# A change to a kernel

A Trainium2 kernel in Tile. Each change is traced through the code before it is run; then its result is given, and at the end why.

## The inputs

From the reference program:

~~~python
D_MODEL = 1024
BATCH = 1
SEQ = 512
DEPTH = 2
MIX_WIDTH = D_MODEL
GDN_WIDTH = MIX_WIDTH // 2
GDN_HEAD_DIM = 128
GDN_HEADS = GDN_WIDTH // GDN_HEAD_DIM
CONV_K = 4
CHUNK = 64
S5_WIDTH = MIX_WIDTH - GDN_WIDTH
S5_GROUP = 16
S5_GROUPS = S5_WIDTH // S5_GROUP
S5_STATE = 64
D_FF = ((8 * D_MODEL // 3 + 127) // 128) * 128
N_MOD = 9
PROJ_WIDTH = 4 * GDN_WIDTH + 2 * GDN_HEADS + S5_WIDTH
EPS = 1e-6
kernel_name = "hybrid_gdn_s5_macaron_block"
~~~

The reference program's inputs, by name, type and shape:

~~~text
x: float32 [1, 512, 1024]
c: float32 [1, 1024]
w_mod: float32 [2, 1024, 9216]
b_mod: float32 [2, 9216]
ff1_norm_pre: float32 [2, 1024]
ff1_norm_post: float32 [2, 1024]
ff1_w_in: float32 [2, 1024, 5632]
ff1_w_out: float32 [2, 2816, 1024]
mix_norm_pre: float32 [2, 1024]
mix_norm_post: float32 [2, 1024]
mix_w_in: float32 [2, 1024, 2568]
conv_w: float32 [2, 4, 1536]
a_log: float32 [2, 4]
dt_bias: float32 [2, 4]
gdn_norm_w: float32 [2, 128]
s5_a_re: float32 [2, 32, 64]
s5_a_im: float32 [2, 32, 64]
s5_log_dt: float32 [2, 32]
s5_b_re: float32 [2, 32, 64, 16]
s5_b_im: float32 [2, 32, 64, 16]
s5_c_re: float32 [2, 32, 16, 64]
s5_c_im: float32 [2, 32, 16, 64]
s5_d: float32 [2, 32, 16]
s5_w_glu: float32 [2, 512, 512]
mix_w_out: float32 [2, 1024, 1024]
ff2_norm_pre: float32 [2, 1024]
ff2_norm_post: float32 [2, 1024]
ff2_w_in: float32 [2, 1024, 5632]
ff2_w_out: float32 [2, 2816, 1024]
~~~

## The kernel

This version passes the check below. Parts that the changes do not touch are left out, as marked.

~~~python
from contextlib import ExitStack
import concourse.bass as bass
import concourse.tile as tile
from concourse import mybir
from concourse._compat import with_exitstack
F32 = mybir.dt.float32
F32R = mybir.dt.float32r
I32 = mybir.dt.int32
AF = mybir.ActivationFunctionType
ALU = mybir.AluOpType
PSUM = bass.MemoryType.PSUM
DRAM = bass.MemoryType.DRAM
SYNC = mybir.DependencyInfo(mybir.DependencyClass.Sync, mybir.DependencyReason.DATA)
P = 128
T = 512
HT = 256
KD = 8
NF = 22
PASSES = ((0, 7), (7, 14), (14, 22))
UFF = 2 * NF + NF
UMIX = 20 + 2 + 8
ULAYER = 2 * UFF + UMIX
EPS = 1e-6
ROUND = 12582912.0
MASKED = -1048576.0
BASE = 8
NSLOT = 67
NHALF = 6
NSQ = 4
NSMALL = {1: 12, 2: 8, 4: 14, 8: 8, 32: 8, 128: 8}
V_NORM = 0
V_BMOD = 48
V_CONV = 120
V_GNW = 168
V_DTB = 169
V_ALOG = 185
NVEC = 201
S_ARE, S_AIM, S_LDT, S_D = 0, 16, 32, 48
S_BRE, S_BIM, S_CRE, S_CIM = 0, 64, 128, 192
C_ID, C_ONE, C_TRI, C_SUF, C_NEG = 0, 128, 256, 384, 512
C_SH = 640
C_BD = 1024
C_BS = 1152
C_LV = 1280
NLV = 4
C_GM = C_LV + 128 * NLV
C_E = C_GM + 2
NCST = C_E + 8
@with_exitstack
def trunk(ctx: ExitStack, tc: tile.TileContext, xT, c, wmod, wun, vecs, wab, s5p, cst_d, out, depth=2):
    nc = tc.nc
    PE, ACT, DVE, POOL = nc.tensor, nc.scalar, nc.vector, nc.gpsimd
    const = ctx.enter_context(tc.tile_pool(name="const", bufs=1))
    big = ctx.enter_context(tc.tile_pool(name="big", bufs=1))
    vec_p = ctx.enter_context(tc.tile_pool(name="vec", bufs=2))
    ar_p = ctx.enter_context(tc.tile_pool(name="arena", bufs=NSLOT))
    hf_p = ctx.enter_context(tc.tile_pool(name="half", bufs=NHALF))
    sq_p = ctx.enter_context(tc.tile_pool(name="sq", bufs=NSQ))
    raw_p = ctx.enter_context(tc.tile_pool(name="raw", bufs=4))
    sm_p = ctx.enter_context(tc.tile_pool(name="small", bufs=4))
    pw_p = ctx.enter_context(tc.tile_pool(name="prep", bufs=1))
    ps_mm = ctx.enter_context(tc.tile_pool(name="psmm", bufs=4, space=PSUM))
    ps_bg = ctx.enter_context(tc.tile_pool(name="psbg", bufs=4, space=PSUM))
    dr_p = ctx.enter_context(tc.tile_pool(name="dram", bufs=1, space=DRAM))
    def slot(name, dt=F32):
        return ar_p.tile([P, T], dt, tag="ar", name=name)
    def small(n, name):
        return sm_p.tile([P, n], F32, tag=f"s{n}", name=name, bufs=NSMALL[n])
    def mmps(name):
        return ps_mm.tile([P, T], F32, tag="mm", name=name)
    def bgps(name):
        return ps_bg.tile([P, T], F32, tag="bg", name=name)
    def q4(t):
        return t.rearrange("p (c i) -> p c i", c=4)
    def col(t, n):
        return t.rearrange("p (a b) -> p a b", b=1).to_broadcast([P, t.shape[1], n])
    def rep(t, n):
        return t.rearrange("p (a b) -> p a b", a=1).to_broadcast([P, n, t.shape[1]])
    x = big.tile([P, KD, T], F32, name="x")
    cst = const.tile([P, NCST], F32, name="cst")
    crow = raw_p.tile([P, 1024], F32, tag="raw", name="crow")
    nc.sync.dma_start(out=crow[0:1], in_=c)
    nc.sync.dma_start(out=cst[:, :2 * P], in_=cst_d[:, :2 * P])
    for k in range(KD):
        nc.sync.dma_start(out=x[:, k], in_=xT[:, k])
    nc.scalar.dma_start(out=cst[:, 2 * P:], in_=cst_d[:, 2 * P:])
    ident = cst[:, C_ID:C_ID + P]
    ones = cst[:, C_ONE:C_ONE + P]
    tri = cst[:, C_TRI:C_TRI + P]
    suf = cst[:, C_SUF:C_SUF + P]
    cb = const.tile([P, 1024], F32, name="cb")
    for i in range(2):
        ps = bgps(f"cb{i}")
        PE.matmul(ps, ones[0:1], crow[0:1, i * T:i * T + T], start=True, stop=True)
        ACT.activation(cb[:, i * T:i * T + T], ps, AF.Silu)
    identr = const.tile([P, P], F32R, name="identr")
    POOL.tensor_copy(identr, ident)
    negr = const.tile([P, T], F32R, name="negr")
    POOL.tensor_copy(q4(negr), rep(cst[:, C_NEG:C_NEG + P], 4))
    junk = const.tile([P, P], F32, name="junk")
    vec = {}
    mod = {}
    def load_vec(l):
        vec[l] = vec_p.tile([P, NVEC], F32, tag="vec", name=f"vec{l}")
        nc.scalar.dma_start(out=vec[l], in_=vecs[l])
        mod[l] = vec_p.tile([P, 72], F32, tag="mod", name=f"mod{l}")
    def gen_mod(l, tiles):
        for n in tiles:
            w = raw_p.tile([P, 1024], F32, tag="raw", name=f"wm{l}_{n}")
            nc.sync.dma_start(out=w, in_=wmod[l, n])
            m = small(1, f"ma{l}_{n}")
            DVE.scalar_tensor_tensor(w, w, 1.0, cb, op0=ALU.mult, op1=ALU.mult, accum_out=m)
            DVE.tensor_tensor(mod[l][:, n:n + 1], m, vec[l][:, V_BMOD + n:V_BMOD + n + 1], op=ALU.add)
            yield
    def modvec(l, i):
        return mod[l][:, 8 * i:8 * i + 8]
    def scale_pre(l, s):
        A = vec_p.tile([P, 8], F32, tag="A", name=f"A{l}_{s}")
        DVE.scalar_tensor_tensor(A, modvec(l, 3 * s + 1), 1.0, vec[l][:, V_NORM + 16 * s:V_NORM + 16 * s + 8],
                                 op0=ALU.add, op1=ALU.mult)
        return A
    def scale_post(l, s):
        G = vec_p.tile([P, 8], F32, tag="G", name=f"G{l}_{s}")
        DVE.scalar_tensor_tensor(G, modvec(l, 3 * s + 2), 1.0 if s == 1 else 0.5,
                                 vec[l][:, V_NORM + 16 * s + 8:V_NORM + 16 * s + 16], op0=ALU.mult, op1=ALU.mult)
        return G
    bg = []
    def tick(n=1):
        for _ in range(n):
            while bg:
                try:
                    next(bg[0])
                    break
                except StopIteration:
                    bg.pop(0)
    def both(*gs):
        gs = list(gs)
        while gs:
            for g in list(gs):
                try:
                    next(g)
                except StopIteration:
                    gs.remove(g)
            yield
    def drain():
        while bg:
            tick()
    class Weights:
        def __init__(self):
            self.i = self.p = 0
            self.q = {}
        def prep(self):
            l, n = divmod(self.p, ULAYER)
            raw = raw_p.tile([P, 1024], F32, tag="raw", name=f"w{l}_{n}")
# ... lines 155 to 165 left out
            self.p += 1
        def prefetch(self, n):
            for _ in range(n):
                if self.p < depth * ULAYER:
                    self.prep()
        def get(self, look):
            while self.p < min(depth * ULAYER, self.i + 1 + look):
                self.prep()
            self.i += 1
            return self.q.pop(self.i - 1)
    W = Weights()
    def mm3(ps, w, j, h, sl, start, stop, shared=False):
        hi, lo = [t[j // 4][:, j % 4 * P:j % 4 * P + P] for t in w]
        PE.matmul(ps, hi, h[0][:, sl], start=start, stop=False, skip_group_check=shared)
        PE.matmul(ps, hi, h[1][:, sl], start=False, stop=False, skip_group_check=shared)
        PE.matmul(ps, lo, h[0][:, sl], start=False, stop=stop, skip_group_check=shared)
    def rsqrt(v, name):
        n = v.shape[1]
        y, t = small(n, name + "y"), small(n, name + "t")
        yi = y.bitcast(I32)
        DVE.tensor_scalar(yi, v.bitcast(I32), 1, None, op0=ALU.logical_shift_right)
        DVE.tensor_scalar(yi, yi, -1.0, float(0x5f3759df), op0=ALU.mult, op1=ALU.add)
        for _ in range(3):
            DVE.tensor_tensor(t, y, y, op=ALU.mult)
            DVE.scalar_tensor_tensor(t, t, -0.5, v, op0=ALU.mult, op1=ALU.mult)
            DVE.scalar_tensor_tensor(y, t, 1.5, y, op0=ALU.add, op1=ALU.mult)
        return y
    HALF = (slice(0, HT), slice(HT, T))
    FULL = slice(0, T)
    def half(name):
        return hf_p.tile([P, HT], F32, tag="hf", name=name)
    def sqhalf(name):
        return sq_p.tile([P, HT], F32, tag="sq", name=name)
    def rms_rows(acc, sl, name):
        n = (sl.stop - sl.start) // P
        ps = bgps(name + "s")
        for j in range(n):
            for i, a in enumerate(acc):
                PE.matmul(ps[:, j:j + 1], a[:, sl.start + j * P:sl.start + j * P + P], ones[:, 0:1],
                          start=i == 0, stop=i == len(acc) - 1)
        v = small(n, name + "v")
        DVE.tensor_scalar(v, ps[:, :n], 1.0 / 1024, EPS, op0=ALU.mult, op1=ALU.add)
        r = rsqrt(v, name)
        ps = bgps(name + "b")
        for j in range(n):
            PE.matmul(ps[:, j * P:j * P + P], r[:, j:j + 1].to_broadcast([P, P]), ident, start=True, stop=True)
        return ps
    def new_h(name):
        return [(slot(f"{name}h{k}", F32R), slot(f"{name}l{k}", F32R)) for k in range(KD)]
    def modulate(h, k, sl, rows, A, sh, name):
        n = sl.stop - sl.start
        t = (half if n == HT else slot)(f"{name}n{k}")
        DVE.scalar_tensor_tensor(t, x[:, k, sl], A, rows[:, :n], op0=ALU.mult, op1=ALU.mult)
        hi, lo = h[k][0][:, sl], h[k][1][:, sl]
        if k % 2:
            ACT.activation(t, t, AF.Identity, bias=sh)
            ACT.copy(hi, t)
            POOL.tensor_tensor(lo, t, hi.bitcast(F32), op=ALU.subtract)
        else:
            ACT.activation(hi, t, AF.Identity, bias=sh)
            DVE.scalar_tensor_tensor(lo, t, sh, hi.bitcast(F32), op0=ALU.add, op1=ALU.subtract)
    class Out:
        def __init__(self, l, s, name, part):
            self.l, self.s, self.name = l, s, name
            self.G = scale_post(l, s)
            self.acc = [slot(f"{name}acc{i}") for i in range(2)]
            self.last = l == depth - 1 and s == 2
            self.part = part is not None
            self.y = part if self.part else [slot(f"{name}y{d}") for d in range(KD)]
            self.h = None
        def add(self, d, sl, ps):
            n = sl.stop - sl.start
            y = self.y[d][:, sl]
            if self.part:
                DVE.tensor_tensor(y, y, ps[:, :n], op=ALU.add)
            else:
                ACT.copy(y, ps[:, :n])
            a = self.acc[d % 2][:, sl]
            if d < 2:
                ACT.activation(a, y, AF.Square)
            else:
                sq = (sqhalf if n == HT else slot)(f"{self.name}s{d}")
                ACT.activation(sq, y, AF.Square)
                (DVE if d == KD - 1 else POOL).tensor_tensor(a, a, sq, op=ALU.add)
            ACT.activation(y, y, AF.Copy, scale=self.G[:, d:d + 1])
        def finish(self, sl):
            nm = f"{self.name}{sl.start}"
            if not self.last and self.h is None:
                l, s = (self.l, self.s + 1) if self.s < 2 else (self.l + 1, 0)
                self.xacc = [slot(f"{self.name}xa{i}") for i in range(2)]
                self.h = new_h(self.name + "h")
                self.A, self.sh = scale_pre(l, s), modvec(l, 3 * s)
            rows = rms_rows(self.acc, sl, nm + "p")
            for k in range(KD):
                y = self.y[k][:, sl]
                DVE.tensor_tensor(y, y, rows[:, :HT], op=ALU.mult)
                e1, e2 = (DVE, POOL) if k % 2 else (POOL, DVE)
                e1.tensor_tensor(x[:, k, sl], x[:, k, sl], y, op=ALU.add)
                if self.last:
                    nc.sync.dma_start(out=out[:, k, sl], in_=x[:, k, sl])
                    continue
                a = self.xacc[k % 2][:, sl]
                if k < 2:
                    ACT.activation(a, x[:, k, sl], AF.Square)
                else:
                    sq = sqhalf(f"{nm}q{k}")
                    ACT.activation(sq, x[:, k, sl], AF.Square)
                    e2.tensor_tensor(a, a, sq, op=ALU.add)
            if self.last:
                return
            rows = rms_rows(self.xacc, sl, nm + "q")
            for k in range(KD):
                modulate(self.h, k, sl, rows, self.A[:, k:k + 1], self.sh[:, k:k + 1], nm)
    def tail(o, nk, k_of, at):
        for i, sl in enumerate(HALF):
            for d in range(KD):
                ps, ks = at(d, i)
                off = sl.start if ps is not None else 0
                if ps is None:
                    ps = mmps(f"{o.name}d{d}")
                for n, kk in enumerate(ks):
                    mm3(ps[:, off:off + HT], hold_w[d], kk, k_of[kk], sl, n == 0 and len(ks) == nk, n == len(ks) - 1,
                        shared=len(ks) < nk)
                o.add(d, sl, ps[:, off:off + HT])
            if i == 0:
                W.prefetch(4)
                with tc.high_priority(400):
                    o.finish(sl)
            else:
                W.prefetch(2)
                with tc.high_priority(200):
                    o.finish(sl)
        hold_w.clear()
    hold_w = {}
    LOOK = 4
    def ff(l, s, h):
        name = f"f{l}{s}"
        part = [None] * KD
        def getw(look=LOOK, ticks=None):
            w = W.get(look)
            tick((2 if W.i % 4 == 0 else 1) if ticks is None else ticks)
            return w
        def evac(j, sl, pg, pu, g):
            n = sl.stop - sl.start
            sg = (half if n == HT else slot)(f"{name}sg{j}")
            ACT.activation(sg, pg[:, :n], AF.Silu)
            DVE.tensor_tensor(sg, sg, pu[:, :n], op=ALU.mult)
            ACT.copy(g[0][:, sl], sg)
            DVE.tensor_tensor(g[1][:, sl], sg, g[0].bitcast(F32)[:, sl], op=ALU.subtract)
        g = {}
        def newg(j):
            g[j] = (slot(f"{name}gh{j}", F32R), slot(f"{name}gl{j}", F32R))
        for p, (j0, j1) in enumerate(PASSES):
            nk = j1 - j0
            js = list(range(j0, j1))
            if p == 0 and l == 0 and s == 0:
                pp = [mmps(f"{name}i{i}") for i in range(4)] + [bgps(f"{name}i{i}") for i in range(4, 6)]
                for k in range(KD):
                    startup_h(h, k)
                    for m in range(6):
                        i = k * 6 + m
                        if i % 8 == 0:
                            w = getw(1, 0)
                        mm3(pp[m], w, i % 8, h[k], FULL, k == 0, k == KD - 1)
                for j in range(3):
                    newg(j)
                    evac(j, FULL, pp[2 * j], pp[2 * j + 1], g[j])
                js = js[3:]
            elif p == 0:
# ... lines 335 to 371 left out
            else:
                o = Out(l, s, name + "o", part)
                def at(d, i):
                    if i == 0:
                        hold_w[d] = getw(min(2, KD - 1 - d), 0)
                    return None, range(nk)
                tail(o, nk, gl, at)
        return o.h
    def gen_prep(l):
        sp = pw_p.tile([P, 64], F32, tag="sp", name=f"sp{l}")
        nc.scalar.dma_start(out=sp, in_=s5p[l, :, 0:64])
        def tiny(nm):
            return pw_p.tile([P, 16], F32, tag="t" + nm, name=f"t{nm}{l}")
        def mul(o, a, b):
            DVE.tensor_tensor(o, a, b, op=ALU.mult)
        def add(o, a, b):
            DVE.tensor_tensor(o, a, b, op=ALU.add)
        def sub(o, a, b):
            DVE.tensor_tensor(o, a, b, op=ALU.subtract)
        def ts(o, a, s1, s2, o0, o1):
            DVE.tensor_scalar(o, a, s1, s2, op0=o0, op1=o1)
        t1, t2 = tiny("1"), tiny("2")
        def cm(nm, ar, ai, br, bi):
            orr, oi = tiny(nm + "r"), tiny(nm + "i")
            mul(t1, ar, br)
            mul(t2, ai, bi)
            sub(orr, t1, t2)
            mul(t1, ar, bi)
            mul(t2, ai, br)
            add(oi, t1, t2)
            return orr, oi
# ... lines 403 to 412 left out
        DVE.tensor_scalar(kq, kq, ROUND, None, op0=ALU.subtract)
# ... lines 414 to 421 left out
        DVE.scalar_tensor_tensor(s, s, 1.0, r, op0=ALU.add, op1=ALU.mult)
# ... lines 423 to 426 left out
        DVE.tensor_scalar(c2, c2, 1.0, None, op0=ALU.add)
# ... lines 428 to 441 left out
        r4 = vec_p.tile([P, 16], F32, tag="r4", name=f"r4{l}")
# ... lines 443 to 466 left out
        dram = dr_p.tile([4, P, 7 * T], F32, tag=f"s5d{l}", name=f"s5d{l}")
        s5d[l] = dram
        gm = cst[:, C_GM:C_GM + 2]
        def pmul(o, a, b):
            POOL.tensor_tensor(o, a, b, op=ALU.mult)
        for ch in range(4):
            qs = slice(4 * ch, 4 * ch + 4)
            def a3(v):
                return v[:, qs].rearrange("p (q a b) -> p q a b", a=1, b=1).to_broadcast([P, 4, 2, 16])
            def a2(v):
                return col(v[:, qs], 16)
            def part_h(off):
                return bc[:, off:off + 64].rearrange("p (q h) -> p q h", h=16)
            def at(v, t):
                return v.rearrange("p (q g t h) -> p t q g h", q=4, g=2, t=4)[:, t]
            def gmask(o, v):
                pmul(o, v.rearrange("p q (a h) -> p q a h", a=1).to_broadcast([P, 4, 2, 16]),
                     gm.rearrange("p (a g b) -> p a g b", a=1, b=1).to_broadcast([P, 4, 2, 16]))
            nm = f"pr{l}{ch}"
            bc = pw_p.tile([P, 256], F32, tag="bc", name=nm + "bc")
            nc.scalar.dma_start(out=bc, in_=s5p[l, :, 64 + 256 * ch:320 + 256 * ch])
            k1 = pw_p.tile([P, P], F32, tag="k1", name=nm + "k1")
            k2 = pw_p.tile([P, P], F32, tag="k2", name=nm + "k2")
# ... lines 490 to 493 left out
            def step(o_r, o_i, i_r, i_i, m_r, m_i):
                pmul(w1, i_r, m_r)
                pmul(w2, i_i, m_i)
                POOL.tensor_tensor(o_r, w1, w2, op=ALU.subtract)
                pmul(w1, i_r, m_i)
                pmul(w2, i_i, m_r)
                POOL.tensor_tensor(o_i, w1, w2, op=ALU.add)
# ... lines 501 to 519 left out
            c0r = pw_p.tile([P, P], F32, tag="c0r", name=nm + "c0r")
            c0n = pw_p.tile([P, P], F32, tag="c0n", name=nm + "c0n")
# ... lines 522 to 529 left out
            gs = pw_p.tile([P, P], F32, tag="gs", name=nm + "gs")
            ACT.copy(gs, ps[:, :P])
            ps = bgps(nm + "sh")
# ... lines 533 to 574 left out
    def gen_s5(l, utc, res, nm0):
        for ch in range(4):
# ... lines 577 to 579 left out
            def table(i):
                t = slot(nm + f"tb{i}")
                nc.scalar.dma_start(out=t, in_=s5d[l][ch, :, i * T:i * T + T])
                return t
# ... lines 584 to 587 left out
            U = slot(nm + "U")
# ... lines 589 to 643 left out
    def gen_head(l, hd, qkv, gates, zs, yk, nm):
# ... lines 645 to 648 left out
        be = beta[:, hs]
        def tr(src, n):
            ps = bgps(nm + n)
            for c in range(4):
                PE.transpose(q4(ps)[:, c], q4(src)[:, c], ident)
            return ps
# ... lines 655 to 664 left out
        DVE.tensor_scalar(ss, ss, EPS, None, op0=ALU.add)
# ... lines 666 to 670 left out
        POOL.tensor_tensor(q4(kb), q4(kh), col(be, P), op=ALU.mult)
# ... lines 672 to 674 left out
        pg = bgps(nm + "pg")
        PE.matmul(pg, suf, trig, start=True, stop=False)
        PE.matmul(pg, identr, negr, start=False, stop=True)
# ... lines 678 to 685 left out
        U = slot(nm + "U")
        DVE.tensor_tensor(U, pu, dec, op=ALU.mult)
# ... lines 688 to 696 left out
        at = slot(nm + "at")
        DVE.tensor_tensor(at, pa, dec, op=ALU.mult)
        yield
        xb, xs = small(4 * BASE, nm + "xb"), small(4 * BASE, nm + "xs")
# ... lines 701 to 708 left out
        X = slot(nm + "X0")
# ... lines 710 to 717 left out
        for lv in range(NLV):
# ... lines 719 to 734 left out
            X = Xn
# ... lines 736 to 744 left out
        ACT.activation(kc, pk, AF.Copy, scale=-1.0)
        o = slot(nm + "o")
        om = small(4, nm + "om")
        S = None
        yield
        for c in range(4):
# ... lines 751 to 773 left out
            S = Sn
            yield
        sq, mv = small(4, nm + "sq"), small(4, nm + "mv")
        DVE.tensor_scalar(sq, r8[:, 0:4], float(P) ** -0.5, None, op0=ALU.mult)
        DVE.tensor_tensor(mv, sq, sq, op=ALU.mult)
        DVE.tensor_tensor(mv, mv, om, op=ALU.mult)
        DVE.tensor_scalar(mv, mv, 1.0 / P, EPS, op0=ALU.mult, op1=ALU.add)
        rr = rsqrt(mv, nm + "rr")
        DVE.tensor_tensor(sq, sq, rr, op=ALU.mult)
        POOL.tensor_tensor(q4(o), q4(o), col(sq, P), op=ALU.mult)
# ... lines 784 to 790 left out
        DVE.tensor_tensor(yl, y, yh.bitcast(F32), op=ALU.subtract)
        yk[hd] = (yh, yl)
    def mixer(l, h):
        name = f"m{l}"
        v = vec[l]
        def conv(src, m):
            o = slot(f"{name}c{m}")
            w = [v[:, V_CONV + 4 * m + j:V_CONV + 4 * m + j + 1] for j in range(4)]
            ACT.activation(o, src, AF.Copy, scale=w[3])
            for s in (1, 2, 3):
                DVE.scalar_tensor_tensor(o[:, s:], src[:, :T - s], w[3 - s], o[:, s:], op0=ALU.mult, op1=ALU.add)
            ACT.activation(o, o, AF.Silu)
            return o
        wab_f = pw_p.tile([P, 64], F32, tag="wabf", name=name + "wabf")
        nc.scalar.dma_start(out=wab_f, in_=wab[l])
        wab_h = pw_p.tile([P, 64], F32R, tag="wabh", name=name + "wabh")
        wab_l = pw_p.tile([P, 64], F32R, tag="wabl", name=name + "wabl")
        DVE.tensor_copy(wab_h, wab_f)
        DVE.tensor_tensor(wab_l, wab_f, wab_h.bitcast(F32), op=ALU.subtract)
        qkv = {}
        ws = [W.get(6 - i) for i in range(6)]
        raws = [slot(f"{name}r{i}") for i in range(6)]
        for sl in HALF:
# ... lines 814 to 823 left out
        ps = mmps(name + "ab")
# ... lines 825 to 831 left out
        ps = bgps(name + "abt")
# ... lines 833 to 835 left out
        def gate(nm, n=16):
            gt[nm] = pw_p.tile([P, n], F32, tag="g" + nm, name=f"{name}g{nm}")
            return gt[nm]
# ... lines 839 to 842 left out
        beta, xg, ax, e1, w1, d1, na, g = [gate(n) for n in ("be", "xg", "ax", "e1", "w1", "d1", "na", "g")]
        ACT.activation(hc(beta), ab3[:, :, 0:4], AF.Exp, scale=-1.0)
        DVE.tensor_scalar(beta, beta, 1.0, None, op0=ALU.add)
# ... lines 846 to 848 left out
        ACT.activation(e1, ax, AF.Exp, scale=-1.0)
        ACT.activation(na, v[:, V_ALOG:V_ALOG + 16], AF.Exp)
        DVE.tensor_scalar(w1, e1, 1.0, None, op0=ALU.add)
        DVE.tensor_scalar(d1, w1, -1.0, None, op0=ALU.add)
        DVE.tensor_tensor(d1, e1, d1, op=ALU.subtract)
        ACT.activation(w1, w1, AF.Ln)
        DVE.tensor_tensor(w1, w1, d1, op=ALU.add)
        DVE.scalar_tensor_tensor(w1, xg, 0.0, w1, op0=ALU.max, op1=ALU.add)
        DVE.scalar_tensor_tensor(g, w1, -1.0, na, op0=ALU.mult, op1=ALU.mult)
        ps = bgps(name + "gc")
# ... lines 859 to 862 left out
        yk = [None] * KD
# ... lines 864 to 867 left out
        s5 = gen_s5(l, utc, s5y, f"{name}s")
        def main1():
            wu = [W.get(LOOK - i) for i in range(4)]
            tt = [slot(f"{name}utc{ch}") for ch in range(4)]
            for t in range(4):
                pu = mmps(f"{name}u{t}")
                for k in range(KD):
                    hi, lo = wu[k // 2][0][k % 2], wu[k // 2][1][k % 2]
                    ht = [hh[:, t:T:4] for hh in h[k]]
                    PE.matmul(pu, ht[0], hi, start=k == 0, stop=False)
                    PE.matmul(pu, ht[1], hi, start=False, stop=False)
                    PE.matmul(pu, ht[0], lo, start=False, stop=k == KD - 1)
                    if k % 2:
                        yield
                for ch in range(4):
                    ACT.copy(tt[ch].rearrange("p (a t h) -> p t a h", a=8, t=4)[:, t],
                             q4(pu)[:, ch].rearrange("p (a h) -> p a h", a=8))
            utc[:] = tt
            for hd in (2, 3):
                for i in range(3):
                    w = W.get(LOOK)
                    ps = mmps(f"{name}p{hd}{i}")
                    for k in range(KD):
                        mm3(ps, w, k, h[k], FULL, k == 0, k == KD - 1)
                        if k % 2:
                            yield
                    qkv[hd, i] = conv(ps, 4 * i + hd)
        pso = {}
        def main2():
            for hd in range(4):
                w = W.get(LOOK)
                ps = mmps(f"{name}z{hd}")
                for k in range(KD):
                    mm3(ps, w, k, h[k], FULL, k == 0, k == KD - 1)
                    if k % 2:
                        yield
                z = slot(f"{name}z{hd}")
                ACT.activation(z, ps, AF.Silu)
                zs[hd] = z
            while None in s5y:
                yield
            for d in range(4):
                if d % 2 == 0:
                    w = W.get(LOOK)
                ps = mmps(f"{name}gl{d}")
                for k in range(4):
                    mm3(ps, w, 4 * (d % 2) + k, s5y[k][1:], FULL, k == 0, k == 3)
                    if k % 2:
                        yield
                sg = slot(f"{name}sg{d}")
                ACT.activation(sg, ps, AF.Sigmoid)
                y, yh, yl = sg, slot(f"{name}syh{d}", F32R), slot(f"{name}syl{d}", F32R)
                DVE.tensor_tensor(y, sg, s5y[d][0], op=ALU.mult)
                ACT.copy(yh, y)
                DVE.tensor_tensor(yl, y, yh.bitcast(F32), op=ALU.subtract)
                yk[4 + d] = (yh, yl)
            s5y.clear()
            while yk[0] is None or yk[1] is None:
                yield
            for d in range(4):
                hold_w[d] = W.get(LOOK)
                pso[d] = mmps(f"{name}od{d}")
                for i, k in enumerate((4, 5, 6, 7, 0, 1)):
                    mm3(pso[d], hold_w[d], k, yk[k], FULL, i == 0, i == 5)
                    if i % 2:
                        yield
        mk = lambda hd: gen_head(l, hd, qkv, gates, zs, yk, f"{name}h{hd}")
        m1, m2 = main1(), main2()
        active = [mk(0), mk(1), s5]
        m = m1
        started = 2
        done = object()
        while active or m is not None:
            for c in list(active):
                for _ in range(2 if c is s5 else 1):
                    if c in active and next(c, done) is done:
                        active.remove(c)
            if m is not None and next(m, done) is done:
                m = m2 if m is m1 else None
            while started < 4 and (started, 2) in qkv and sum(c is not s5 for c in active) < 2:
# ... lines 948 to 950 left out
        def at(d, i):
            if d not in hold_w:
                hold_w[d] = W.get(min(2, KD - 1 - d))
            return (pso[d], (2, 3)) if d < 4 else (None, range(KD))
        tail(o, KD, yk, at)
        return o.h
    def startup_h(h, k):
        for i in (1, 0):
            for _ in gen_mod(0, [8 * i + k]):
                pass
        A = small(1, f"A0_{k}")
        DVE.scalar_tensor_tensor(A, mod[0][:, 8 + k:9 + k], 1.0, vec[0][:, V_NORM + k:V_NORM + k + 1],
                                 op0=ALU.add, op1=ALU.mult)
        modulate(h, k, FULL, first["rows"], A, mod[0][:, k:k + 1], "x0")
    first = {}
    load_vec(0)
    h = new_h("h0")
    xacc = [slot(f"xa0{i}") for i in range(2)]
    for k in range(KD):
        a = xacc[k % 2]
        if k < 2:
            ACT.activation(a, x[:, k], AF.Square)
        else:
            sq = slot(f"x0q{k}")
            ACT.activation(sq, x[:, k], AF.Square)
            (POOL if k % 2 else DVE).tensor_tensor(a, a, sq, op=ALU.add)
    first["rows"] = rms_rows(xacc, FULL, "x0")
    for l in range(depth):
        if l == 0:
            bg.append(both(gen_mod(0, range(16, 72)), gen_prep(0)))
        else:
            bg.append(gen_mod(l, range(32, 72)))
# ... lines 983 to 985 left out
        if l + 1 < depth:
            load_vec(l + 1)
            bg.append(both(gen_mod(l + 1, range(32)), gen_prep(l + 1)))
        h = ff(l, 2, h)
        drain()
def _cols(w, n):
    return w.reshape(-1, n, 128).transpose(0, 2, 1)
def pack(inp):
    import numpy as np
    f = {k: np.asarray(v) for k, v in inp.items()}
    L = f["w_mod"].shape[0]
# ... lines 997 to 1000 left out
    def mt(w, m):
        return w[:, m * P:(m + 1) * P].reshape(KD, P, P).transpose(1, 0, 2).reshape(P, 1024)
    def tiles(w, order):
        t = [w[k * P:(k + 1) * P, d * P:(d + 1) * P] for d, k in order]
        return [np.concatenate(t[i:i + 8], axis=1) for i in range(0, len(t), 8)]
    def ffu(wi, wo, head=False):
        u = []
        if head:
            c = np.concatenate([wi[:, m * P:(m + 1) * P] for j in range(3) for m in (j, NF + j)], axis=1)
            u += tiles(c, [(m, k) for k in range(KD) for m in range(6)])
        for j0, j1 in PASSES:
            for j in range(3 if head and j0 == 0 else j0, j1):
                u += [mt(wi, j), mt(wi, NF + j)]
            u += tiles(wo, [(d, k) for d in range(KD) for k in range(j0, j1)])
        return u
# ... lines 1016 to 1031 left out
    rows = lambda v: np.broadcast_to(np.repeat(v, 4, axis=-1)[:, None, :], (L, P, 16))
# ... lines 1033 to 1048 left out
    lo, hi = i[:, None], i[None, :]
# ... lines 1050 to 1052 left out
    sh = [(lo // 64 == hi // 64) & (lo % 16 == hi % 16) & (pt(lo) == pt(hi) + dl) for dl in (1, 2, 3)]
# ... lines 1054 to 1058 left out
_ORDER = ["xT", "c", "wmod", "wun", "vecs", "wab", "s5p", "cst"]
def kernel(**inputs):
# ... lines 1061 to 1066 left out
    for name in _ORDER:
        a = packed[name]
        arrays[f"in_{name}"] = a
        args.append(nc.dram_tensor(f"in_{name}", a.shape, mybir.dt.from_np(a.dtype), kind="ExternalInput").ap())
    args.append(nc.dram_tensor("out_0", (P, KD, T), F32, kind="ExternalOutput").ap())
# ... lines 1072 to 1077 left out
~~~

## The check

Each version is built for the chip and then run in the instruction-level simulator with its race detector on. The run must end, and the outputs must be finite and agree with the reference within bounds. A version can fail by a data race, a semaphore race, a deadlock, NaN or inf, wrong values, a read of memory that it has not written, or a refusal by the build. The simulator fills memory that was never written with NaN and refuses most reads of bytes that still belong to an earlier tile. Tile gives a tile its slot at its first write; tiles of one tag take their slots in the order in which the code first writes them, while other ready work may be reordered; a deadlock over slots is found when the kernel is built.

## Change 1, to the kernel above

~~~diff
--- before.py
+++ after.py
@@ -24,9 +24,9 @@
 ROUND = 12582912.0
 MASKED = -1048576.0
 BASE = 8
-NSLOT = 67
-NHALF = 6
-NSQ = 4
+NSLOT = 65
+NHALF = 4
+NSQ = 2
 NSMALL = {1: 12, 2: 8, 4: 14, 8: 8, 32: 8, 128: 8}
 V_NORM = 0
 V_BMOD = 48
@@ -80,10 +80,9 @@
     cst = const.tile([P, NCST], F32, name="cst")
     crow = raw_p.tile([P, 1024], F32, tag="raw", name="crow")
     nc.sync.dma_start(out=crow[0:1], in_=c)
-    nc.sync.dma_start(out=cst[:, :2 * P], in_=cst_d[:, :2 * P])
+    nc.scalar.dma_start(out=cst[:, :2 * P], in_=cst_d[:, :2 * P])
     for k in range(KD):
         nc.sync.dma_start(out=x[:, k], in_=xT[:, k])
-    nc.scalar.dma_start(out=cst[:, 2 * P:], in_=cst_d[:, 2 * P:])
     ident = cst[:, C_ID:C_ID + P]
     ones = cst[:, C_ONE:C_ONE + P]
     tri = cst[:, C_TRI:C_TRI + P]
@@ -94,9 +93,18 @@
         PE.matmul(ps, ones[0:1], crow[0:1, i * T:i * T + T], start=True, stop=True)
         ACT.activation(cb[:, i * T:i * T + T], ps, AF.Silu)
     identr = const.tile([P, P], F32R, name="identr")
-    POOL.tensor_copy(identr, ident)
-    negr = const.tile([P, T], F32R, name="negr")
-    POOL.tensor_copy(q4(negr), rep(cst[:, C_NEG:C_NEG + P], 4))
+    negr = const.tile([P, P], F32R, name="negr")
+    def rest():
+        behind(nc.scalar.dma_start(out=cst[:, 2 * P:], in_=cst_d[:, 2 * P:]))
+        POOL.tensor_copy(identr, ident)
+        POOL.tensor_copy(negr, cst[:, C_NEG:C_NEG + P])
+    after = {}
+    def behind(i):
+        if "act" in after:
+            tc.add_manual_dep(i.ins, after["act"].ins.name, mybir.DependencyInfo(
+                mybir.DependencyClass.NoSync, mybir.DependencyReason.DATA), reason="off the critical path")
+        return i
+    first = {}
     junk = const.tile([P, P], F32, name="junk")
     vec = {}
     mod = {}
@@ -203,8 +211,9 @@
             for i, a in enumerate(acc):
                 PE.matmul(ps[:, j:j + 1], a[:, sl.start + j * P:sl.start + j * P + P], ones[:, 0:1],
                           start=i == 0, stop=i == len(acc) - 1)
-        v = small(n, name + "v")
+        v = vec_p.tile([P, n], F32, tag="sxxi", name=name + "v", bufs=1)
         DVE.tensor_scalar(v, ps[:, :n], 1.0 / 1024, EPS, op0=ALU.mult, op1=ALU.add)
+        first["v"] = v
         r = rsqrt(v, name)
         ps = bgps(name + "b")
         for j in range(n):
@@ -219,98 +228,163 @@
         hi, lo = h[k][0][:, sl], h[k][1][:, sl]
         if k % 2:
             ACT.activation(t, t, AF.Identity, bias=sh)
-            ACT.copy(hi, t)
+            first["last"] = ACT.copy(hi, t)
             POOL.tensor_tensor(lo, t, hi.bitcast(F32), op=ALU.subtract)
         else:
-            ACT.activation(hi, t, AF.Identity, bias=sh)
+            first["last"] = ACT.activation(hi, t, AF.Identity, bias=sh)
             DVE.scalar_tensor_tensor(lo, t, sh, hi.bitcast(F32), op0=ALU.add, op1=ALU.subtract)
+    def stat_tile(i, name):
+        return sq_p.tile([P, HT], F32, tag="st" if i != "x" else "stx", name=name, bufs=5 if i != "x" else 2)
+    def acc_tile(i, name):
+        return hf_p.tile([P, HT], F32, tag=f"acc{i}", name=name, bufs=1)
+    sxx = {}
+    def gen_xstat(name):
+        for i, sl in enumerate(HALF):
+            acc = acc_tile("x", f"{name}xa{i}")
+            for k in range(KD):
+                if k == 0:
+                    behind(ACT.activation(acc, x[:, k, sl], AF.Square))
+                else:
+                    t = stat_tile("x", f"{name}xs{i}{k}")
+                    behind(ACT.activation(t, x[:, k, sl], AF.Square))
+                    POOL.tensor_tensor(acc, acc, t, op=ALU.add)
+                yield
+            ps = bgps(f"{name}xp{i}")
+            for j in range(2):
+                PE.matmul(ps[:, j:j + 1], acc[:, j * P:j * P + P], ones[:, 0:1], start=True, stop=True)
+            sxx[i] = vec_p.tile([P, 2], F32, tag=f"sxx{i}", name=f"{name}sxx{i}")
+            DVE.tensor_scalar(sxx[i], ps[:, :2], 1.0 / 1024, EPS, op0=ALU.mult, op1=ALU.add)
+            yield
+    def bcast(r, name):
+        ps = bgps(name)
+        for j in range(r.shape[1]):
+            PE.matmul(ps[:, j * P:j * P + P], r[:, j:j + 1].to_broadcast([P, P]), ident, start=True, stop=True)
+        return ps
     class Out:
         def __init__(self, l, s, name, part):
-            self.l, self.s, self.name = l, s, name
+            self.name = name
             self.G = scale_post(l, s)
-            self.acc = [slot(f"{name}acc{i}") for i in range(2)]
             self.last = l == depth - 1 and s == 2
             self.part = part is not None
-            self.y = part if self.part else [slot(f"{name}y{d}") for d in range(KD)]
-            self.h = None
+            self.y = part if self.part else {}
+            self.stats = 1 if self.last else 3
+            self.acc = {}
+            self.end = {}
+            if not self.last:
+                l, s = (l, s + 1) if s < 2 else (l + 1, 0)
+                self.A, self.sh = scale_pre(l, s), modvec(l, 3 * s)
+                self.h = None
         def add(self, d, sl, ps):
-            n = sl.stop - sl.start
-            y = self.y[d][:, sl]
+            i = sl.start // HT
+            nm = f"{self.name}{i}{d}"
+            if d not in self.y:
+                self.y[d] = slot(f"{self.name}y{d}")
+            y, g = self.y[d][:, sl], self.G[:, d:d + 1]
+            src = ps
             if self.part:
-                DVE.tensor_tensor(y, y, ps[:, :n], op=ALU.add)
+                DVE.tensor_tensor(y, y, ps, op=ALU.add)
+                src = y
             else:
-                ACT.copy(y, ps[:, :n])
-            a = self.acc[d % 2][:, sl]
-            if d < 2:
-                ACT.activation(a, y, AF.Square)
+                ACT.activation(y, src, AF.Copy, scale=g)
+            new = []
+            for j in range(self.stats):
+                t = acc_tile(j, f"{nm}a{j}") if d == 0 else stat_tile(j, f"{nm}s{j}")
+                new.append(t)
+                if j < 2:
+                    ACT.activation(t, src, AF.Square, scale=g if j else 1.0)
+            if self.part:
+                ACT.activation(y, y, AF.Copy, scale=g)
+            if self.stats == 3:
+                DVE.tensor_tensor(new[2], x[:, d, sl], y, op=ALU.mult)
+            if d == 0:
+                self.acc[i] = new
+            elif d < KD - 1:
+                for j, t in enumerate(new):
+                    (POOL if j < 2 else DVE).tensor_tensor(self.acc[i][j], self.acc[i][j], t, op=ALU.add)
             else:
-                sq = (sqhalf if n == HT else slot)(f"{self.name}s{d}")
-                ACT.activation(sq, y, AF.Square)
-                (DVE if d == KD - 1 else POOL).tensor_tensor(a, a, sq, op=ALU.add)
-            ACT.activation(y, y, AF.Copy, scale=self.G[:, d:d + 1])
+                self.end[i] = new
         def finish(self, sl):
+            i = sl.start // HT
             nm = f"{self.name}{sl.start}"
+            ps = bgps(nm + "s")
+            for q in range(self.stats):
+                for j in range(2):
+                    for t in (self.end[i], self.acc[i]):
+                        PE.matmul(ps[:, 2 * q + j:2 * q + j + 1], t[q][:, j * P:j * P + P], ones[:, 0:1],
+                                  start=t is self.end[i], stop=t is self.acc[i])
+            v = small(2, nm + "v")
+            DVE.tensor_scalar(v, ps[:, :2], 1.0 / 1024, EPS, op0=ALU.mult, op1=ALU.add)
+            r1 = rsqrt(v, nm + "r")
+            row1 = bcast(r1, nm + "b")
             if not self.last and self.h is None:
-                l, s = (self.l, self.s + 1) if self.s < 2 else (self.l + 1, 0)
-                self.xacc = [slot(f"{self.name}xa{i}") for i in range(2)]
                 self.h = new_h(self.name + "h")
-                self.A, self.sh = scale_pre(l, s), modvec(l, 3 * s)
-            rows = rms_rows(self.acc, sl, nm + "p")
+            if not self.last:
+                u = small(2, nm + "u")
+                DVE.tensor_tensor(u, r1, ps[:, 2:4], op=ALU.mult)
+                DVE.scalar_tensor_tensor(u, ps[:, 4:6], 2.0, u, op0=ALU.mult, op1=ALU.add)
+                DVE.tensor_tensor(u, u, r1, op=ALU.mult)
+                DVE.scalar_tensor_tensor(u, u, 1.0 / 1024, sxx[i], op0=ALU.mult, op1=ALU.add)
+                DVE.tensor_scalar(u, u, EPS, None, op0=ALU.max)
+                row2 = bcast(rsqrt(u, nm + "q"), nm + "c")
             for k in range(KD):
                 y = self.y[k][:, sl]
-                DVE.tensor_tensor(y, y, rows[:, :HT], op=ALU.mult)
-                e1, e2 = (DVE, POOL) if k % 2 else (POOL, DVE)
-                e1.tensor_tensor(x[:, k, sl], x[:, k, sl], y, op=ALU.add)
+                DVE.tensor_tensor(y, y, row1[:, :HT], op=ALU.mult)
+                (POOL if k % 2 else DVE).tensor_tensor(x[:, k, sl], x[:, k, sl], y, op=ALU.add)
                 if self.last:
                     nc.sync.dma_start(out=out[:, k, sl], in_=x[:, k, sl])
-                    continue
-                a = self.xacc[k % 2][:, sl]
-                if k < 2:
-                    ACT.activation(a, x[:, k, sl], AF.Square)
                 else:
-                    sq = sqhalf(f"{nm}q{k}")
-                    ACT.activation(sq, x[:, k, sl], AF.Square)
-                    e2.tensor_tensor(a, a, sq, op=ALU.add)
-            if self.last:
-                return
-            rows = rms_rows(self.xacc, sl, nm + "q")
-            for k in range(KD):
-                modulate(self.h, k, sl, rows, self.A[:, k:k + 1], self.sh[:, k:k + 1], nm)
-    def tail(o, nk, k_of, at):
+                    modulate(self.h, k, sl, row2, self.A[:, k:k + 1], self.sh[:, k:k + 1], nm)
+    def finish(o, i):
+        W.prefetch(4 if i == 0 else 2)
+        with tc.high_priority(400 if i == 0 else 200):
+            o.finish(HALF[i])
+    def tail_ff(o, nk, gl):
+        hold = []
         for i, sl in enumerate(HALF):
             for d in range(KD):
-                ps, ks = at(d, i)
-                off = sl.start if ps is not None else 0
-                if ps is None:
-                    ps = mmps(f"{o.name}d{d}")
-                for n, kk in enumerate(ks):
-                    mm3(ps[:, off:off + HT], hold_w[d], kk, k_of[kk], sl, n == 0 and len(ks) == nk, n == len(ks) - 1,
-                        shared=len(ks) < nk)
-                o.add(d, sl, ps[:, off:off + HT])
-            if i == 0:
-                W.prefetch(4)
-                with tc.high_priority(400):
-                    o.finish(sl)
-            else:
-                W.prefetch(2)
-                with tc.high_priority(200):
-                    o.finish(sl)
+                if i == 0:
+                    hold.append(W.get(min(2, KD - 1 - d)))
+                ps = mmps(f"{o.name}d{d}")
+                for kk in range(nk):
+                    mm3(ps[:, :HT], hold[d], kk, gl[kk], sl, kk == 0, kk == nk - 1)
+                o.add(d, sl, ps[:, :HT])
+            finish(o, i)
+    def tail_mix(o, yk, pso):
+        for d in range(KD):
+            if d in pso:
+                for kk in (2, 3):
+                    mm3(pso[d], hold_w[d], kk, yk[kk], HALF[0], False, kk == 3, shared=True)
+                o.add(d, HALF[0], pso[d])
+                continue
+            hold_w[d] = W.get(min(2, KD - 1 - d))
+            ps = mmps(f"{o.name}d{d}")
+            for kk in range(KD):
+                mm3(ps[:, :HT], hold_w[d], kk, yk[kk], HALF[0], kk == 0, kk == KD - 1)
+            o.add(d, HALF[0], ps[:, :HT])
+        finish(o, 0)
+        for d in range(KD):
+            ps = mmps(f"{o.name}d{d}")
+            for kk in range(KD):
+                mm3(ps[:, :HT], hold_w[d], kk, yk[kk], HALF[1], kk == 0, kk == KD - 1)
+            o.add(d, HALF[1], ps[:, :HT])
+        finish(o, 1)
         hold_w.clear()
     hold_w = {}
-    LOOK = 4
+    LOOK = 3
+    ML = 3
     def ff(l, s, h):
         name = f"f{l}{s}"
         part = [None] * KD
         def getw(look=LOOK, ticks=None):
             w = W.get(look)
-            tick((2 if W.i % 4 == 0 else 1) if ticks is None else ticks)
+            tick((2 if W.i % 3 == 0 else 1) if ticks is None else ticks)
             return w
         def evac(j, sl, pg, pu, g):
             n = sl.stop - sl.start
             sg = (half if n == HT else slot)(f"{name}sg{j}")
             ACT.activation(sg, pg[:, :n], AF.Silu)
             DVE.tensor_tensor(sg, sg, pu[:, :n], op=ALU.mult)
-            ACT.copy(g[0][:, sl], sg)
+            after["act"] = ACT.copy(g[0][:, sl], sg)
             DVE.tensor_tensor(g[1][:, sl], sg, g[0].bitcast(F32)[:, sl], op=ALU.subtract)
         g = {}
         def newg(j):
@@ -319,18 +393,18 @@
             nk = j1 - j0
             js = list(range(j0, j1))
             if p == 0 and l == 0 and s == 0:
-                pp = [mmps(f"{name}i{i}") for i in range(4)] + [bgps(f"{name}i{i}") for i in range(4, 6)]
+                pp = [mmps(f"{name}i{i}") for i in range(4)] + [bgps(f"{name}i{i}") for i in range(4, 8)]
                 for k in range(KD):
                     startup_h(h, k)
-                    for m in range(6):
-                        i = k * 6 + m
-                        if i % 8 == 0:
-                            w = getw(1, 0)
-                        mm3(pp[m], w, i % 8, h[k], FULL, k == 0, k == KD - 1)
-                for j in range(3):
+                    w = getw(2, 0)
+                    for m in range(8):
+                        mm3(pp[m], w, m, h[k], FULL, k == 0, k == KD - 1)
+                for j in range(4):
                     newg(j)
                     evac(j, FULL, pp[2 * j], pp[2 * j + 1], g[j])
-                js = js[3:]
+                js = js[4:]
+                rest()
+                bg.append(both(gen_mod(0, range(16, 72)), gen_prep(0)))
             elif p == 0:
                 ws = [getw(6 - i, 0) for i in range(6)]
                 for j in range(3):
@@ -371,15 +445,11 @@
                         DVE.tensor_tensor(part[d], part[d], ps, op=ALU.add)
             else:
                 o = Out(l, s, name + "o", part)
-                def at(d, i):
-                    if i == 0:
-                        hold_w[d] = getw(min(2, KD - 1 - d), 0)
-                    return None, range(nk)
-                tail(o, nk, gl, at)
-        return o.h
+                tail_ff(o, nk, gl)
+        return None if o.last else o.h
     def gen_prep(l):
         sp = pw_p.tile([P, 64], F32, tag="sp", name=f"sp{l}")
-        nc.scalar.dma_start(out=sp, in_=s5p[l, :, 0:64])
+        behind(nc.scalar.dma_start(out=sp, in_=s5p[l, :, 0:64]))
         def tiny(nm):
             return pw_p.tile([P, 16], F32, tag="t" + nm, name=f"t{nm}{l}")
         def mul(o, a, b):
@@ -484,7 +554,7 @@
                      gm.rearrange("p (a g b) -> p a g b", a=1, b=1).to_broadcast([P, 4, 2, 16]))
             nm = f"pr{l}{ch}"
             bc = pw_p.tile([P, 256], F32, tag="bc", name=nm + "bc")
-            nc.scalar.dma_start(out=bc, in_=s5p[l, :, 64 + 256 * ch:320 + 256 * ch])
+            behind(nc.scalar.dma_start(out=bc, in_=s5p[l, :, 64 + 256 * ch:320 + 256 * ch]))
             k1 = pw_p.tile([P, P], F32, tag="k1", name=nm + "k1")
             k2 = pw_p.tile([P, P], F32, tag="k2", name=nm + "k2")
             w1 = k1.rearrange("p (q g h) -> p q g h", q=4, g=2)
@@ -674,7 +744,7 @@
         yield
         pg = bgps(nm + "pg")
         PE.matmul(pg, suf, trig, start=True, stop=False)
-        PE.matmul(pg, identr, negr, start=False, stop=True)
+        PE.matmul(q4(pg), identr, rep(negr, 4), start=False, stop=True)
         dec = slot(nm + "dec")
         ACT.activation(dec, pg, AF.Exp)
         kbT = slot(nm + "kbT")
@@ -799,10 +869,10 @@
             ACT.activation(o, src, AF.Copy, scale=w[3])
             for s in (1, 2, 3):
                 DVE.scalar_tensor_tensor(o[:, s:], src[:, :T - s], w[3 - s], o[:, s:], op0=ALU.mult, op1=ALU.add)
-            ACT.activation(o, o, AF.Silu)
+            after["act"] = ACT.activation(o, o, AF.Silu)
             return o
         wab_f = pw_p.tile([P, 64], F32, tag="wabf", name=name + "wabf")
-        nc.scalar.dma_start(out=wab_f, in_=wab[l])
+        behind(nc.scalar.dma_start(out=wab_f, in_=wab[l]))
         wab_h = pw_p.tile([P, 64], F32R, tag="wabh", name=name + "wabh")
         wab_l = pw_p.tile([P, 64], F32R, tag="wabl", name=name + "wabl")
         DVE.tensor_copy(wab_h, wab_f)
@@ -867,7 +937,7 @@
         gates = (beta, g, eg)
         s5 = gen_s5(l, utc, s5y, f"{name}s")
         def main1():
-            wu = [W.get(LOOK - i) for i in range(4)]
+            wu = [W.get(ML-i) for i in range(4)]
             tt = [slot(f"{name}utc{ch}") for ch in range(4)]
             for t in range(4):
                 pu = mmps(f"{name}u{t}")
@@ -885,7 +955,7 @@
             utc[:] = tt
             for hd in (2, 3):
                 for i in range(3):
-                    w = W.get(LOOK)
+                    w = W.get(ML)
                     ps = mmps(f"{name}p{hd}{i}")
                     for k in range(KD):
                         mm3(ps, w, k, h[k], FULL, k == 0, k == KD - 1)
@@ -895,7 +965,7 @@
         pso = {}
         def main2():
             for hd in range(4):
-                w = W.get(LOOK)
+                w = W.get(ML)
                 ps = mmps(f"{name}z{hd}")
                 for k in range(KD):
                     mm3(ps, w, k, h[k], FULL, k == 0, k == KD - 1)
@@ -908,7 +978,7 @@
                 yield
             for d in range(4):
                 if d % 2 == 0:
-                    w = W.get(LOOK)
+                    w = W.get(ML)
                 ps = mmps(f"{name}gl{d}")
                 for k in range(4):
                     mm3(ps, w, 4 * (d % 2) + k, s5y[k][1:], FULL, k == 0, k == 3)
@@ -924,35 +994,34 @@
             s5y.clear()
             while yk[0] is None or yk[1] is None:
                 yield
-            for d in range(4):
-                hold_w[d] = W.get(LOOK)
-                pso[d] = mmps(f"{name}od{d}")
+            for d in range(8):
+                hold_w[d] = W.get(min(ML, 7 - d))
+                if d % 2 == 0:
+                    bank = mmps(f"{name}od{d}")
+                pso[d] = bank[:, d % 2 * HT:d % 2 * HT + HT]
                 for i, k in enumerate((4, 5, 6, 7, 0, 1)):
-                    mm3(pso[d], hold_w[d], k, yk[k], FULL, i == 0, i == 5)
+                    mm3(pso[d], hold_w[d], k, yk[k], HALF[0], d % 2 == 0 and i == 0, i == 5, shared=True)
                     if i % 2:
                         yield
         mk = lambda hd: gen_head(l, hd, qkv, gates, zs, yk, f"{name}h{hd}")
         m1, m2 = main1(), main2()
-        active = [mk(0), mk(1), s5]
+        xst = gen_xstat(name)
+        active = [mk(0), mk(1), s5, xst]
         m = m1
         started = 2
         done = object()
         while active or m is not None:
             for c in list(active):
-                for _ in range(2 if c is s5 else 1):
-                    if c in active and next(c, done) is done:
-                        active.remove(c)
-            if m is not None and next(m, done) is done:
-                m = m2 if m is m1 else None
-            while started < 4 and (started, 2) in qkv and sum(c is not s5 for c in active) < 2:
+                if next(c, done) is done:
+                    active.remove(c)
+            for _ in range(3):
+                if m is not None and next(m, done) is done:
+                    m = m2 if m is m1 else None
+            while started < 4 and (started, 2) in qkv:
                 active.append(mk(started))
                 started += 1
         o = Out(l, 1, name + "o", None)
-        def at(d, i):
-            if d not in hold_w:
-                hold_w[d] = W.get(min(2, KD - 1 - d))
-            return (pso[d], (2, 3)) if d < 4 else (None, range(KD))
-        tail(o, KD, yk, at)
+        tail_mix(o, yk, pso)
         return o.h
     def startup_h(h, k):
         for i in (1, 0):
@@ -962,30 +1031,30 @@
         DVE.scalar_tensor_tensor(A, mod[0][:, 8 + k:9 + k], 1.0, vec[0][:, V_NORM + k:V_NORM + k + 1],
                                  op0=ALU.add, op1=ALU.mult)
         modulate(h, k, FULL, first["rows"], A, mod[0][:, k:k + 1], "x0")
-    first = {}
+        after["act"] = first["last"]
     load_vec(0)
     h = new_h("h0")
-    xacc = [slot(f"xa0{i}") for i in range(2)]
+    xacc = slot("xa0")
     for k in range(KD):
-        a = xacc[k % 2]
-        if k < 2:
-            ACT.activation(a, x[:, k], AF.Square)
+        if k == 0:
+            ACT.activation(xacc, x[:, k], AF.Square)
         else:
             sq = slot(f"x0q{k}")
             ACT.activation(sq, x[:, k], AF.Square)
-            (POOL if k % 2 else DVE).tensor_tensor(a, a, sq, op=ALU.add)
-    first["rows"] = rms_rows(xacc, FULL, "x0")
+            DVE.tensor_tensor(xacc, xacc, sq, op=ALU.add)
+    rows = rms_rows([xacc], FULL, "x0")
+    first["rows"] = slot("x0rows")
+    ACT.copy(first["rows"], rows)
+    sxx[0], sxx[1] = first["v"][:, 0:2], first["v"][:, 2:4]
     for l in range(depth):
-        if l == 0:
-            bg.append(both(gen_mod(0, range(16, 72)), gen_prep(0)))
-        else:
-            bg.append(gen_mod(l, range(32, 72)))
+        if l:
+            bg.append(both(gen_xstat(f"f{l}0"), gen_mod(l, range(32, 72))))
         h = ff(l, 0, h)
         drain()
         h = mixer(l, h)
         if l + 1 < depth:
             load_vec(l + 1)
-            bg.append(both(gen_mod(l + 1, range(32)), gen_prep(l + 1)))
+            bg.append(both(gen_xstat(f"f{l}2"), gen_mod(l + 1, range(32)), gen_prep(l + 1)))
         h = ff(l, 2, h)
         drain()
 def _cols(w, n):
@@ -1006,10 +1075,10 @@
     def ffu(wi, wo, head=False):
         u = []
         if head:
-            c = np.concatenate([wi[:, m * P:(m + 1) * P] for j in range(3) for m in (j, NF + j)], axis=1)
-            u += tiles(c, [(m, k) for k in range(KD) for m in range(6)])
+            c = np.concatenate([wi[:, m * P:(m + 1) * P] for j in range(4) for m in (j, NF + j)], axis=1)
+            u += tiles(c, [(m, k) for k in range(KD) for m in range(8)])
         for j0, j1 in PASSES:
-            for j in range(3 if head and j0 == 0 else j0, j1):
+            for j in range(4 if head and j0 == 0 else j0, j1):
                 u += [mt(wi, j), mt(wi, NF + j)]
             u += tiles(wo, [(d, k) for d in range(KD) for k in range(j0, j1)])
         return u
~~~

### Trace

1. Hunks in order.
- Constants: tag "ar" 67→65 slots, "hf" 6→4, "sq" 4→2.
- `cst[:, :256]` load moves to the ACT queue; the load of `cst[:, 256:]`, `identr` and `negr` (now [128,128]) move into `rest()`; `behind` adds NoSync edges to `after["act"]`.
- `rms_rows`: `v` gets tag "sxxi" (bufs=1), kept as `first["v"]`.
- `modulate` records `first["last"]`. New tags: "st" (5), "stx" (2), acc0/1/2/x (1 each), sxx0/sxx1 (2 each); new `gen_xstat`, `bcast`.
- `Out`: three statistics, second norm formed algebraically; `tail` becomes `tail_ff` and `tail_mix`; LOOK 4→3.
- Startup uses 8 PSUM tiles; `pack` packs 4 head columns pairs.
- `gen_head`: mask matmul through `rep(negr, 4)`.
- `main2`: eight `pso[d]`, two per bank; mixer loop reordered, limit of two heads removed, `xst` added.
- Main: one `xacc`, `first["rows"]` copied to SBUF, `gen_xstat` queued.

2. Is `cst[:, 256:]` read before `rest()`? Startup reads `ones`, `ident` (columns 0–255) only. `gen_prep(0)` (`gm`) is appended after `rest()`, and `tri`, `suf`, `identr`, `negr` are read in the mixer. In `behind`, `after["act"]` is always an instruction traced earlier, so each edge points backwards and no cycle forms.

3. Startup PSUM. Four "mm" and four "bg" slots are needed. `cb0`, `cb1`, `x0s` are consumed early; `x0b` is freed by `ACT.copy(first["rows"], rows)`. `modulate` now reads the SBUF copy, and `getw(2, 0)` ticks nothing. Eight tiles fit eight slots. Unit count: head 8 units (k=0..7, 8 tiles each) + j=4..6 gives 6, total 14; earlier 6 + 8 = 14. UFF = 66 holds. Tile `m` of unit `k` is (m,k), matching `mm3(pp[m], w, m, h[k]…)`.

4. SBUF change per partition: ar −4096, hf −2048, sq −2048, negr −1536 = −9728 B; acc +4096, st +5120, stx +2048, small tags about +130 = +11394 B. Net about +1.7 KiB; the total cannot be formed with `prep` and `gen_prep` partly left out.

5. Algebra of `finish`. With y' = G·src, x' = x + r1·y'. Σx'² = Σx² + 2r1Σx·y' + r1²Σy'². Columns 0:2 hold Σsrc², 2:4 hold Σ(g·src)², 4:6 hold Σx·y'. u = (r1·S1 + 2·S2)·r1/1024 + sxx, with sxx = mean(x²)+EPS. The formula matches. In the `part` case squares read y before `ACT.activation(y, y, AF.Copy, scale=g)`, and `new[2]` reads it after. The six column groups open and close one after another; a later start clears bits only, data stay.

6. Is `sxx[i]` current at every `finish`?
- ff(0,0): `first["v"][:, 0:2]`, `[:, 2:4]`, token blocks 0–1 and 2–3, matching the halves.
- mixer: `xst` ends inside the while loop, before `Out`.
- ff(0,2): `gen_xstat("f02")` in `both` needs 19 ticks; two passes fetch about 43 units with ticks, so it ends before `tail_ff`.
- ff(1,0): likewise. ff(1,2): `last`, no read.
Each `gen_xstat` reads x after the previous `finish` wrote it. `gen_mod(0, 16..71)`: `Out(0,0)` needs mod columns up to 39 (G 16–23, sh 24–31, A 32–39), 24 ticks, now at `__init__`; units fetched after startup and before `Out` number 6+7+14+7+16 = 50, enough if the omitted lines 335–371 tick by default. `Out(0,2)` needs mod[1][0:16], 16 ticks.

7. Slot cycles in `Out`. "st": d=1..6 write three tiles, each freed by its add. d=7 holds three in `end[i]` until the matmuls of `finish`, which follow directly; 3 ≤ 5. acc tags bufs=1: half 1's d=0 write waits on `finish(0)` matmuls, traced earlier. "bg" in `finish`: ps and row1, then row1 and row2 live together, 2 ≤ 4. "hf": one `t` per `modulate`, freed by its hi/lo writers.

8. Shared banks in `main2`. d=0: `start` only at i=0, on columns 0–255, clearing bits over the bank. The Trainium skill, "PSUM — Partial Sum Buffer", states that a start clears the written bits of the whole 2 KiB bank, and that one start on the first matmul with disjoint columns is a working idiom. d=1 starts with `start=False` on columns 256–511, bits clear, so it overwrites. d=0's six k-steps finish before d=1. In `tail_mix`, kk=2,3 accumulate onto set bits; no start touches those banks. `o.add` reads `pso[0]` on ACT while PE adds to `pso[1]` in the same bank; both are views of one tile `bank`, and Tile orders same-bank pairs of two engines within a tile. Four banks fill the four "mm" slots; earlier mm tiles (z, gl) are consumed. The second-half loop takes "mm" tiles after the first `add`s free banks; kk runs 0..7 with `yk[2]`, `yk[3]` set once `active` is empty.

9. Mask matmul. `q4(pg)` is [128,4,128] contiguous, 512 columns; `rep(negr, 4)` is a moving operand with a step-0 middle dim, partitions from dim 0. The values equal the old replicated `negr`. The Trainium skill does not say whether a step-0 float32r moving operand is refused; this stays open, small.

10. Weights. `main2` now holds eight units from d=0..7 until the end of `tail_mix`, with look 3,3,3,3,3,2,1,0, so at most eight are prepared. Unit count 6+4+6+4+2+8 = 30 = UMIX. Each unit is a hi/lo pair of [128,512] halves; `prep` lines 155–165 are left out, so the pool is not printed. If "ar", eight units take 32 slots.

11. Arena pressure at that point, under that reading. Earlier: four held plus look 4 gave eight units as well (d=3 prepares through 7), with 67 slots. Now 65 slots, and `h` (16) is dead after the z matmuls. Live: 32 weights, `yk` 4–7,0,1 = 12, heads 2 and 3 with qkv up to 6, zs 2, working tiles. `main2` now advances three steps per round, and heads 2 and 3 can overlap heads 0 and 1 without the old limit. While `h` is live: 16 + weights (up to 16–28) + tt 4 + qkv up to 12 + s5 tiles + up to four heads' working tiles. Head and s5 bodies are left out, so the peak cannot be summed. "bg" is shared by four heads, s5 and `xst`; `gen_xstat` frees its `ps` before yielding, while what heads hold across yields is not printed.

12. Arena in tails. `tail_mix`: 32 weights + 16 yk + 8 y = 56; `finish(0)` prefetches 4 units (16) and `new_h` 16, exceeding 65 in trace order; the old code had acc and xacc (4 more) with the same prefetch and 67 slots, and the new one drops those 4 against 2 slots lost. The margin is 2 better. `first["rows"]` adds one slot at startup while `xacc` drops one.

13. Weighing. Values, written-bit handling and writer-before-reader checks close on printed lines. The open risks are a slot deadlock in the mixer (steps 10–11), SBUF growth of 1.7 KiB, and the broadcast operand. None follows with certainty from printed lines. The riskiest new access is the start-less first matmul into `pso[1]`, closed by `d % 2 == 0 and i == 0` clearing the bank first. The forecast is a pass, with a deadlock at build as the next candidate.

Verdict before the run: it passes the check (chance of passing: 57 in 100).

### Result

The version read memory that it had not written, or went out of bounds.

~~~text
RuntimeError: Attempt to read data for sbuf tensor f00oy0_3633 (id: 693) accessed memory that's potentially conflicting with
  - wl0_54_0_3258 (line 66, id: 642)
~~~

## Trying a fix

The message says a read of `f00oy0_3633` touched bytes conflicting with `wl0_54_0_3258`, both made by `slot` (line 66). In `ff(0,0)` the last pass hands `Out` the list `part`, so `self.y = part`. The new test `if d not in self.y` means keys for the mixer's dict, but values for a list: 0 equals no tile, so `self.y[0]` is replaced by a fresh `f00oy0`. `DVE.tensor_tensor(y, y, ps, op=ALU.add)` then reads it before any write, in a slot last used by unit 54, and the partial sums are lost; each half repeats this. A repair must allocate only without `part`. Guarding that line mends all eight `d` in both halves; `d in pso` is safe, as `pso` is a dict.

~~~diff
--- before.py
+++ after.py
@@ -278,5 +278,5 @@
             i = sl.start // HT
             nm = f"{self.name}{i}{d}"
-            if d not in self.y:
+            if not self.part and d not in self.y:
                 self.y[d] = slot(f"{self.name}y{d}")
             y, g = self.y[d][:, sl], self.G[:, d:d + 1]
~~~

With `part`, the add reads the accumulated tiles again and nothing is allocated; the mixer still makes eight tiles, once each. The build had already passed the slot deadlock check with up to 16 extra `y` allocations per tail, so arena pressure falls in the tail, though the `part` tiles now stay live through the last pass and the schedule shifts. A race, or wrong values in the algebraic norm or the shared banks, could have been hidden behind this early stop. The printed formulas and bank starts hold, so a pass is likelier. Chance of passing: 82 in 100.

The patched version passed the check.

The run confirms that the guard cures the fault; it gives up no part of the change and adds no wait. Eager allocation of the mixer's eight tiles in `__init__`, as before and with the membership test removed, would by the code also mend it (not run). The message prints line 66, the `return` of `slot`, beside `wl0_54_0_3258`; that `f00oy0` also comes from `slot` is read from the code. That `wl0_54_0_3258` is a weight tile of unit 54 is inferred from its name, since `prep` is partly left out. The patched version was not run on a chip.

## Why change 1 failed

The rule comes from the code, namely Python's `in`: on a list it tests the elements, on a dict the keys. Before the change `add` had the same accumulation into `y` but no membership test, so `self.y[d]` stayed the `part` tile.

A chip would be harmed too (not run): by the code, the first two passes are dropped and stale bytes are added in every `ff`.

The trace in hindsight. No step traced `if d not in self.y:`. Step 5 looked at the same function and wrote "In the `part` case squares read y before `ACT.activation(y, y, AF.Copy, scale=g)`", assuming `y` was the partial sum without asking who had written it. Step 13's "writer-before-reader checks close on printed lines" was therefore false.

Step 6's "about 43 units with ticks" is miscounted: two passes are 42 units, six fetched by `getw(6 - i, 0)` without ticks, leaving at most 36, since the other fetches are in lines left out. Its conclusion stands. Step 4 likely understates the saving, since no printed line calls `sqhalf` any more.

The lines behind the open risks (mixer slot deadlock, SBUF growth, `rep(negr, 4)`) stand unchanged in the patched version, which built and simulated cleanly; on a chip they are not run.

To carry over. Where a change allocates a tile lazily behind `if key not in container`, evaluate the test for each type the container can have (list or dict), and confirm that the first instruction on the resulting tile writes it rather than reads it.
